# A change to a kernel

A Trainium2 kernel in raw Bass. Each change is traced through the code before it is run; then its result is given, and at the end why.

## The inputs

From the reference program:

~~~python
D_MODEL = 1024
BATCH = 1
SEQ = 512
DEPTH = 1
HEAD_DIM = 64
DIL_GROUPS = ((128, 1), (512, 4), (2048, 16))
DIL_HEADS_PER_GROUP = 4
N_DIL_HEADS = DIL_HEADS_PER_GROUP * len(DIL_GROUPS)
N_SB_HEADS = 8
DIL_WIDTH = N_DIL_HEADS * HEAD_DIM
DIL_OUT_WIDTH = DIL_HEADS_PER_GROUP * HEAD_DIM
SB_WIDTH = N_SB_HEADS * HEAD_DIM
D_FF = 4 * D_MODEL
BLOCK = 128
RMS_EPS = 1e-6
NEG_INF = -1e30
IN_COLS = 3 * DIL_WIDTH + 3 * SB_WIDTH + 2 * D_MODEL
SPLITS = (DIL_WIDTH, 2 * DIL_WIDTH, 3 * DIL_WIDTH,
          3 * DIL_WIDTH + SB_WIDTH, 3 * DIL_WIDTH + 2 * SB_WIDTH, 3 * DIL_WIDTH + 3 * SB_WIDTH,
          3 * DIL_WIDTH + 3 * SB_WIDTH + D_MODEL)
CHUNK = 64
N_META = 16
EPS = 1e-6
POOL_WIDTH = 512
POOL_GROUPS = 4
POOL_GROUP_DIM = POOL_WIDTH // POOL_GROUPS
POOL_WINDOWS = (2, 4, 8, 16)
GLA_HEADS = 4
GLA_DK = 64
GLA_DV = 128
GLA_KEY = GLA_HEADS * GLA_DK
GLA_VAL = GLA_HEADS * GLA_DV
GLA_GATE_RANK = 16
GLA_TAU = 16.0
D_FF_2 = 4 * D_MODEL
def setup_inputs(seed=0):
    out = dict(first_inputs(seed))
    for name, value in second_inputs(seed + 1).items():
        if name != "x":
            out[name + "_2"] = value
    return out
def setup_inputs(seed=0):
    import zlib
    import numpy as np
    out = dict(_drawn_inputs(seed))
    spreads = {}
    factors = {'norm_mix_g': 4.122,
     'b_gate': 8.0,
     'b_gate_2': 3.797,
     'gla_norm_2': 4.107,
     'norm_mlp_g': 4.287}
    for name, (base, spread) in spreads.items():
        noise = np.random.default_rng([zlib.crc32(name.encode()), seed]).standard_normal(out[name].shape)
        drawn = base * np.exp(spread * noise) if base else spread * noise
        out[name] = __import__('jax').numpy.asarray(drawn.astype(out[name].dtype))
    for name, factor in factors.items():
        out[name] = (out[name] * factor).astype(out[name].dtype)
    return out
~~~

## The kernel

This version passes the check below. Parts that the changes do not touch are left out, as marked.

~~~python
from contextlib import ExitStack
import concourse.bass as bass
from concourse import mybir
F32 = mybir.dt.float32
F32R = mybir.dt.float32r
I32 = mybir.dt.int32
U32 = mybir.dt.uint32
ALU = mybir.AluOpType
ACT = mybir.ActivationFunctionType
AX_X = mybir.AxisListType.X
P = 128
DM = 1024
KT = DM // P
S1 = 512
META = 16
S2 = META + S1
ONE, ALL, REAL = 1, 2, 3
HALF2 = S2 // 2
DH = 64
# ... lines 20 to 22 left out
NEG = -1.0e30
EPS = 1.0e-6
DILATIONS = (1, 4, 16)
SLOPES = [2.0 ** (-8.0 * (i + 1) / 12) for i in range(12)]
DIL_STEPS = 21
SB_STEPS = 38
CH, NCH = 64, 9
# ... lines 30 to 52 left out
def make_loads():
    loads, t = [], 0
    def add(name, at, kt, slabs):
# ... lines 56 to 58 left out
    def wide(name, base, tiles, kt=KT):
# ... lines 60 to 124 left out
def build(nc, d):
# ... lines 126 to 128 left out
    for p, (_, _, kt, n, t) in enumerate(loads):
# ... lines 130 to 143 left out
    with ctx:
        def sb(name, shape, dt=F32):
            return ctx.enter_context(nc.sbuf_tensor(name, shape, dt))
        def sem(name):
            return ctx.enter_context(nc.semaphore(name))
        X = sb("X", [P, KT, S2])
        Ah, Al = sb("Ah", [P, KT, S2], F32R), sb("Al", [P, KT, S2], F32R)
        Bh, Bl = sb("Bh", [P, KT, S2], F32R), sb("Bl", [P, KT, S2], F32R)
        raw = sb("raw", [P, 2, 2 * DM])
        wh, wl = sb("wh", [P, 2, DM], F32R), sb("wl", [P, 2, DM], F32R)
        F = sb("F", [P, 2, S2])
        SQ = sb("SQ", [P, 2, META + S2])
        SS, RS = sb("SS", [P, S2]), sb("RS", [P, S2])
        ident, ones = sb("ident", [P, P]), sb("ones", [P, P])
# ... lines 158 to 163 left out
        AR = 19456
        arena = sb("arena", [P, AR])
        ps = ctx.enter_context(nc.psum_tensor("ps", [P, 8, 512], F32))
        def region(at, *shape):
            n = 1
            for s in shape:
                n *= s
            assert at + n <= AR, (at, shape)
            v = arena[:, at:at + n]
            if len(shape) == 2:
# ... lines 174 to 184 stand in the diff
        qb, kb = region(1792, 4, 512), region(3840, 4, 512)
        Vnb = region(5888, 4, 512)
        GB = region(7936, 8, 512)
        Zs, Es, Cs = region(12032, 2, 512), region(13056, 2, 512), region(14080, 2, 512)
        PTb = region(512, 2, 512)
        onatb = SQ[:, 0, 0:512]
        vtb = region(512, 2, 512)
# ... lines 192 to 200 stand in the diff
        Kn = region(3328, 2, CH * 8)
        GB2 = region(0, 8, S1)
        Ed = region(4480, 2, S1)
        Qp, Kp = region(5504, 2, S1), region(6528, 2, S1)
        st = region(4480, 2, 8 * P)
# ... lines 206 to 224 left out
        wsum = SQ
# ... lines 226 to 229 left out
        params_in, gain_in = sem("params_in"), sem("gain_in")
        x_in = [sem(f"x_in{i}") for i in range(4)]
        w_landed = [sem("w_landed0"), sem("w_landed1")]
        hi_ready, lo_ready = sem("hi_ready"), sem("lo_ready")
        slab_done, evac_done = sem("slab_done"), sem("evac_done")
        f_ready, hi_split, act_ready = sem("f_ready"), sem("hi_split"), sem("act_ready")
        sq_ready, ss_done = sem("sq_ready"), sem("ss_done")
# ... lines 237 to 243 stand in the diff
        xt_psum, xt_copied, meta_psum, meta_copied = (
            sem("xt_psum"), sem("xt_copied"), sem("meta_psum"), sem("meta_copied"))
        vtrans_done, vnat_copied = sem("vtrans_done"), sem("vnat_copied")
        gate_done = sem("gate_done")
        scores_done, logits_done, max_done, negmax_ready, probs_ready = (
            sem("scores_done"), sem("logits_done"), sem("max_done"), sem("negmax_ready"), sem("probs_ready"))
        pt_psum, pt_copied, pv_done, rden_done, o_norm = (
            sem("pt_psum"), sem("pt_copied"), sem("pv_done"), sem("rden_done"), sem("o_norm"))
        oT_psum, oa_hi, oa_ready = sem("oT_psum"), sem("oa_hi"), sem("oa_ready")
        sb_scores, z_done, sb_abs, sb_exp, sb_ln = (
            sem("sb_scores"), sem("z_done"), sem("sb_abs"), sem("sb_exp"), sem("sb_ln"))
        sb_sp, sb_scan, sb_la, sb_probs = sem("sb_sp"), sem("sb_scan"), sem("sb_la"), sem("sb_probs")
        sb_pt_psum, sb_pt_copied, sb_pv = sem("sb_pt_psum"), sem("sb_pt_copied"), sem("sb_pv")
        ob_nat, obT_psum, ob_hi, ob_ready = sem("ob_nat"), sem("obT_psum"), sem("ob_hi"), sem("ob_ready")
        gain2_ready, meta_sum, meta_hi, meta_split = (
            sem("gain2_ready"), sem("meta_sum"), sem("meta_hi"), sem("meta_split"))
        sq2_ready, ss2_done, sqrt1_ready, ms1_step = (
            sem("sq2_ready"), sem("ss2_done"), sem("sqrt1_ready"), sem("ms1_step"))
        x_normed = sem("x_normed")
        zeros2_ready = sem("zeros2_ready")
        gu_psum, u_ready, u_abs, u_exp, u_ln, la_ready, bs_ready, ebe_ready = (
            sem("gu_psum"), sem("u_ready"), sem("u_abs"), sem("u_exp"), sem("u_ln"), sem("la_ready"),
            sem("bs_ready"), sem("ebe_ready"))
        vr_psum, vr_copied = sem("vr_psum"), sem("vr_copied")
        d_ready, d_abs, d_exp, qk_ready, mm_done, sc_done = (
            sem("d_ready"), sem("d_abs"), sem("d_exp"), sem("qk_ready"), sem("mm_done"), sem("sc_done"))
        kn_psum, kn_copied, kv_psum, st_done = sem("kn_psum"), sem("kn_copied"), sem("kv_psum"), sem("st_done")
        o_psum, o_copied, o_sq, o_stat, o_ms, o_sqrt, o_rstd, o_scaled = (
            sem("o_psum"), sem("o_copied"), sem("o_sq"), sem("o_stat"), sem("o_ms"), sem("o_sqrt"),
            sem("o_rstd"), sem("o_scaled"))
        win_done = sem("win_done")
        silu_tanh, silu_done = sem("silu_tanh"), sem("silu_done")
        y_ready, y_psum, y_copied, y_low, y_high, out_done = (
            sem("y_ready"), sem("y_psum"), sem("y_copied"), sem("y_low"), sem("y_high"), sem("out_done"))
        def dense_psum(t, kind):
            if kind == ONE:
                return ps[:, t % 2, :]
            bank = 2 * ((t + 1) % 2)
            if kind == REAL:
                return ps[:, bank, :]
            return ps[:, bank:bank + 2, 0:HALF2]
# ... lines 285 to 293 left out
        def raw_half(p_slot, half, kt, n):
            return raw[:, p_slot, 0:kt * n * P].rearrange("p (k n) -> p k n", k=kt)[
                :, :, half * P:(half + 1) * P]
        def raw_slab(t):
            p, half, kt, n = slab[t]
# ... lines 299 to 312 stand in the diff
            b = LEVELS[l] if l < len(LEVELS) else CH
            at = b // 2 - 1 if l < len(LEVELS) else CH - 1
            v = bS[:, j, c0 * CH:(c0 + 8) * CH].rearrange("p (a b) -> p a b", b=b)
            return v, v[:, :, at:at + 1].to_broadcast([P, S1 // b, b]), b
        U_DIAG, U_END, U_START = 2 * len(LEVELS), 2 * len(LEVELS) + 2, 2 * len(LEVELS) + 4
        def exp_no(y):
            return y if y < U_DIAG else y - 2
        NORMED, HIDDEN = {ONE: (Bh, Bl), REAL: (Ah, Al)}, {ONE: (Ah, Al), REAL: (Bh, Bl)}
        MLPS = {ONE: (T_MLP, N_HID, first_mlp), REAL: (T2_MLP, N2_HID, second_mlp)}
        block = ctx.enter_context(nc.Block())
        @block.sync
        def _(sp):
            def load_x(i):
                at = slice(i * 256, (i + 1) * 256)
                sp.dma_start(xnat[:, :, at], d["x"][0].rearrange("(a p) d -> p a d", p=P)[:, :, at])\
                  .then_inc(x_in[i], 16)
            def params():
                row = 0
                for name, n in (("norm_mlp_g", 8), ("norm_final_g", 8), ("norm_mix_2", 8),
                                ("norm_ffn_2", 8), ("norm_final_2", 8), ("b_gate", 16), ("b_gate_2", 2),
                                ("pool_scale_2", 4), ("gla_norm_2", 4)):
                    v = d[name] if len(d[name].shape) == 1 else d[name][0]
# ... lines 335 to 345 left out
            def mlp_loads(which, w1, w2):
                t0, _, p0 = MLPS[which]
                with sp.Fori(0, CHUNKS - 1) as c:
                    for i in range(8):
                        sp.wait_ge(lo_ready, t0 + 16 * c + 2 * i - 2)
                        if i < 4:
                            src = w1[:, bass.ds(c * DM + i * 256, 256)]
                        else:
                            src = w2[bass.ds(c * DM, DM), (i - 4) * 256:(i - 3) * 256]
# ... lines 355 to 367 left out
            mlp_loads(ONE, d["w_mlp_in"][0], d["w_mlp_out"][0])
# ... lines 369 to 379 left out
        def _(pool):
            step = 0
            def after(ins):
                nonlocal step
                step += 1
                ins.then_inc(pool_step, 1)
                pool.wait_ge(pool_step, step)
            after(pool.memset(ident[:, :], 0.0))
# ... lines 388 to 394 stand in the diff
            def add_squares(norm, kind):
                w = width(kind)
                if norm >= 1:
                    pool.wait_ge(stat_done, norm)
                for m in range(KT - 1):
                    f = 8 * norm + m
                    pool.wait_ge(sq_ready, f + 1)
                    if m == 0:
                        pool.tensor_copy(SS[:, 0:w], SQ[:, f % 2, 0:w]).then_inc(ss_done, 1)
                    else:
# ... lines 405 to 418 stand in the diff
                    v = masks[64 * h:64 * h + 64, i, :].rearrange("p (a b) -> p a b", b=b)
                    after(pool.affine_select(out=v, in_=v, compare_op=ALU.is_ge, fill=0.0, base=0,
                                             pattern=[[-b, CH // b], [0, b]], channel_multiplier=1))
                    after(pool.affine_select(out=v, in_=v, compare_op=ALU.is_ge, fill=0.0, base=b - 1,
                                             pattern=[[b, CH // b], [0, b]], channel_multiplier=-1))
            add_squares(1, ONE)
# ... lines 425 to 428 left out
            after(pool.memset(reset, 1.0))
# ... lines 430 to 432 left out
            pool.tensor_tensor(gain2, vecT[:, G_FIN:G_FIN + KT], g2, ALU.mult)
            pool.tensor_tensor(meta2, X[:, :, 0:META], g2.unsqueeze(2).to_broadcast([P, KT, META]), ALU.mult)\
                .then_inc(gain2_ready, 1)
            after(pool.tensor_tensor(msq, X[:, :, 0:META], X[:, :, 0:META], ALU.mult))
            after(pool.tensor_tensor(msq[:, 0:4, :], msq[:, 0:4, :], msq[:, 4:8, :], ALU.add))
            after(pool.tensor_tensor(msq[:, 0:2, :], msq[:, 0:2, :], msq[:, 2:4, :], ALU.add))
            pool.tensor_tensor(SS2[:, 0:META], msq[:, 0, :], msq[:, 1, :], ALU.add).then_inc(meta_sum, 1)
            pool.wait_ge(stat_done, 2)
            for m in range(KT - 1):
                f = 16 + m
                pool.wait_ge(sq_ready, f + 1)
                if m == 0:
                    pool.tensor_copy(SS[:, 0:S1], SQ[:, f % 2, 0:S1]).then_inc(ss_done, 1)
                else:
                    pool.wait_ge(ss_done, f)
                    pool.tensor_tensor(SS[:, 0:S1], SS[:, 0:S1], SQ[:, f % 2, 0:S1], ALU.add).then_inc(ss_done, 1)
# ... lines 449 to 455 left out
            done = 0
            for g in range(4):
                pool.wait_ge(evac_done, T2_A + g + 1)
# ... lines 459 to 463 left out
                for k in range(g + 1):
# ... lines 465 to 470 left out
                    pool.wait_ge(win_done, done)
# ... lines 472 to 475 left out
        def _(act):
            def convert(t):
# ... lines 478 to 482 left out
                if t >= 2:
                    act.wait_ge(slab_done, t - 1)
                act.activation(w_slab(wh, t % 2, kt), raw_slab(t), ACT.Copy).then_inc(hi_ready, 1)
            def split(n, dst, src):
                act.wait_ge(f_ready, staged(n))
                act.activation(dst, src, ACT.Copy).then_inc(hi_split, 1)
            def square(norm, m, kind):
# ... lines 490 to 492 left out
                src = X[:, m, S2 - width(kind):S2]
                act.activation(SQ[:, f % 2, 0:width(kind)], src, ACT.Square).then_inc(sq_ready, 1)
            def feed(norm, n, m, col, kind, dst=None, ready=None):
# ... lines 496 to 499 left out
                act.activation((Ah if dst is None else dst)[:, m, 0:width(kind)], X[:, m, S2 - width(kind):S2],
                               ACT.Copy, scale=vecT[:, col + m:col + m + 1]).then_inc(hi_split, 1)
                if m < KT - 1:
                    square(norm, m, kind)
            def stats(norm):
                act.wait_ge(ms_ready, norm + 1)
                act.activation(RS[:, 0:S1], RS[:, 0:S1], ACT.Sqrt).then_inc(sqrt_ready, 1)
            def gate(t, g, col=None):
                act.wait_ge(evac_done, t + 1)
                act.activation(g, g, ACT.Tanh, bias=halfb[:, col:col + 1] if col is not None else 0.0,
                               scale=0.5).then_inc(gate_done, 1)
            def mlp_chunk(which, c, last):
                t0, n0, p0 = MLPS[which]
                w = width(which)
                for j in range(16):
                    t = t0 + j
                    def weights():
                        if last and j >= 14:
                            convert(t + 16 * c + 2)
                        else:
# ... lines 520 to 522 left out
                            act.wait_ge(slab_done, t + 16 * c + 1)
# ... lines 524 to 531 left out
                    elif last:
                        m = j - 8
                        act.wait_ge(evac_done, t + 16 * c + 1)
                        square(2 if which == ONE else 4, m, which)
                        if which == ONE:
# ... lines 537 to 545 left out
                            if m == 0:
                                act.activation(Bh[:, :, 0:META], meta2, ACT.Copy).then_inc(meta_hi, 1)
# ... lines 548 to 563 left out
            for m in range(KT):
                feed(0, N_MIX + m, m, G_MIX, ONE, ready=lambda: act.wait_ge(xt_copied, m + 1))
# ... lines 566 to 570 left out
            def v_copy(i, dst):
                act.wait_ge(vtrans_done, i + 1)
                act.activation(dst, ps[:, 6 + i % 2, :].rearrange("p (a b) -> p a b", a=4), ACT.Copy)\
                   .then_inc(vnat_copied, 1)
            for t in range(T_QKV_A + 3, T_GATE_A):
                convert(t + 1)
                if t == T_QKV_A + 9:
                    act.wait_ge(vec_ready, 1)
                    act.activation(halfb[:, :], vecT[:, B_GATE:B_GATE + 16], ACT.Copy, scale=0.5)\
                       .then_inc(halfb_ready, 1)
                if t >= T_QKV_A + 14:
                    v_copy(t - 14, Vna[:, :, (t - 14) * P:(t - 13) * P])
            for i in (4, 5):
# ... lines 584 to 605 stand in the diff
                elif u % 2 == 0:
                    convert(T_GATE_A + u // 2 + 1)
                if u >= 8 and u % 4 == 0:
                    oa_hi_copy(u // 4 - 2)
                if 0 <= u - 2 < 16:
# ... lines 611 to 637 left out
            def sb_copy(w):
# ... lines 639 to 642 left out
                act.activation(PTb[:, w % 2, 0:nk], ps[:, 4 + w % 2, 0:nk], ACT.Copy).then_inc(sb_pt_copied, 1)
            def sb_out(n):
# ... lines 645 to 647 left out
                act.activation(onatb, ps[:, 6, :], ACT.Copy).then_inc(ob_nat, 1)
            def ob_hi_copy(n):
                act.wait_ge(obT_psum, n + 1)
                act.activation(Bh[:, 2:6, n * P:(n + 1) * P],
                               ps[:, 7, :].rearrange("p (a b) -> p a b", a=4), ACT.Copy).then_inc(ob_hi, 1)
# ... lines 653 to 678 left out
            for m in range(KT):
                if m >= 1:
                    convert(T_OUT + m + 1)
                feed(1, N_MLP + m, m, G_MLP, ONE, Bh, lambda: act.wait_ge(evac_done, T_OUT + m + 1))
# ... lines 683 to 798 left out
        def _(dve):
# ... lines 800 to 809 left out
            def add_square(norm, m, kind):
# ... lines 811 to 814 left out
                dve.tensor_tensor(SS[:, 0:w], SS[:, 0:w], SQ[:, f % 2, 0:w], ALU.add).then_inc(ss_done, 1)
            def feed(norm, n, m, col, kind, hi=None, lo=None):
# ... lines 817 to 821 left out
                dve.scalar_tensor_tensor(out=lo[:, m, 0:w], in0=X[:, m, S2 - w:S2], scalar=vecT[:, col + m:col + m + 1],
                                         in1=hi[:, m, 0:w], op0=ALU.mult, op1=ALU.subtract).then_inc(act_ready, 1)
            def stats(norm):
                dve.wait_ge(stat_done, norm + 1)
                dve.tensor_scalar(RS[:, 0:S1], ps[:, 7, :], 1.0 / DM, EPS, ALU.mult, ALU.add).then_inc(ms_ready, 1)
                dve.wait_ge(sqrt_ready, norm + 1)
                dve.reciprocal(RS[:, 0:S1], RS[:, 0:S1]).then_inc(rstd_ready, 1)
                dve.wait_ge(rstd_ready, norm + 1)
            def scaled(t, dst, kind, rows=P):
                scale = RS[0:rows, META:S2] if kind == REAL else RS[0:rows, 0:width(kind)]
                dve.wait_ge(slab_done, t + 1)
                dve.tensor_tensor(tokens(dst, kind), dense_psum(t, kind)[0:rows], tokens(scale, kind), ALU.mult)\
                   .then_inc(evac_done, 1)
            def gated(t, no, g, dst, kind):
                dve.wait_ge(slab_done, t + 1)
                dve.wait_ge(gate_done, no + 1)
                dve.scalar_tensor_tensor(out=dst, in0=g, scalar=1.0, in1=dense_psum(t, kind),
                                         op0=ALU.add, op1=ALU.mult).then_inc(evac_done, 1)
            def add_half(t, m, kind):
                dve.wait_ge(slab_done, t + 1)
                x = X[:, m, META:S2]
                dve.scalar_tensor_tensor(out=x, in0=dense_psum(t, kind), scalar=0.5, in1=x,
                                         op0=ALU.mult, op1=ALU.add).then_inc(evac_done, 1)
            def add_residual(t, ps_t, m, kind):
                dve.wait_ge(slab_done, t + 1)
                dve.tensor_tensor(X[:, m, META:S2], X[:, m, META:S2], dense_psum(ps_t, kind), ALU.add)\
                   .then_inc(evac_done, 1)
            def mlp_chunk(which, c, last):
                t0, n0, p0 = MLPS[which]
                w = width(which)
                for j in range(16):
                    t = t0 + j
                    def weights():
                        if last and j >= 14:
                            convert(t + 16 * c + 2)
                        else:
                            dve.wait_ge(hi_ready, t + 16 * c + 3)
                            dve.tensor_tensor(w_slab(wl, t % 2, KT), raw_half((p0 + (j + 2) // 2) % 2, j % 2, KT, 2),
                                              w_slab(wh, t % 2, KT), ALU.subtract).then_inc(lo_ready, 1)
                    if j < 7:
                        weights()
                    if j < 8:
                        f = F[:, (n0 + j) % 2, 0:w]
                        dve.wait_ge(slab_done, t + 16 * c + 1)
                        dve.tensor_tensor(f, dense_psum(t, which), RS[:, 0:w], ALU.mult).then_inc(evac_done, 1)
                        dve.wait_ge(evac_done, t + 16 * c + 1)
# ... lines 868 to 872 left out
                    else:
                        add_residual(t + 16 * c, t, j - 8, which)
                        if last:
                            m = j - 8
                            if m == KT - 1:
                                add_square(2 if which == ONE else 4, m, which)
                            if which == ONE:
                                if m == KT - 1:
# ... lines 881 to 883 left out
                                    dve.tensor_tensor(SS2[:, META:S2], SS2[:, META:S2], SQ2[:, m % 2, :], ALU.add)\
                                       .then_inc(ss2_done, 1)
                                dve.wait_ge(hi_split, N2_MIX + m + 1)
                                dve.scalar_tensor_tensor(out=Bl[:, m, META:S2], in0=X[:, m, META:S2],
                                                         scalar=gain2[:, m:m + 1], in1=Bh[:, m, META:S2],
                                                         op0=ALU.mult, op1=ALU.subtract).then_inc(act_ready, 1)
                                if m == 0:
                                    dve.wait_ge(meta_hi, 1)
                                    dve.tensor_tensor(Bl[:, :, 0:META], meta2, Bh[:, :, 0:META], ALU.subtract)\
                                       .then_inc(meta_split, 1)
                    if j >= 7:
                        weights()
            def mlp(which):
                with dve.Fori(0, CHUNKS - 1) as c:
# ... lines 898 to 913 stand in the diff
                dve.tensor_copy(X[:, :, 0:META], ps[:, 4, 0:KT * META].rearrange("p (a b) -> p a b", a=KT))\
                   .then_inc(meta_copied, 1)
                dve.wait_ge(vec_ready, 1)
            dve.wait_ge(gain_psum, 1)
            dve.tensor_copy(vecT[:, G_MIX:G_MIX + KT], ps[:, 5, 0:KT]).then_inc(gain_ready, 1)
            dve.wait_ge(gain_ready, 1)
            for m in range(KT):
                dve.wait_ge(xt_psum, m + 1)
                dve.tensor_copy(X[:, m, META:S2], ps[:, (2, 3, 6, 7)[m % 4], :]).then_inc(xt_copied, 1)
                if m >= 1:
                    feed(0, N_MIX + m - 1, m - 1, G_MIX, ONE)
# ... lines 925 to 982 stand in the diff
                    dve.wait_ge(scores_done, 16)
                if i >= 10:
                    dve.wait_ge(vtrans_done, 6 + i - 9)
                scaled(t, qb[:, i, :] if i < 4 else kb[:, i - 4, :] if i < 8 else vtb[:, i % 2, :], ONE)
            for u in range(DIL_STEPS):
# ... lines 988 to 991 left out
                elif u % 2 == 0 and u >= 2:
                    scaled(T_GATE_A + u // 2 - 1, GA[:, u // 2 - 1, :], ONE)
# ... lines 994 to 997 left out
                if u >= 8 and u % 4 == 0:
                    oa_lo(u // 4 - 2)
# ... lines 1000 to 1005 left out
            def sb_z(w):
# ... lines 1007 to 1011 left out
                dve.scalar_tensor_tensor(out=Zs[:, w % 2, 0:nk], in0=ps[:, 2 + w % 2, 0:nk], scalar=0.125,
                                         in1=SBM[:, 512 - nk:512], op0=ALU.mult, op1=ALU.add).then_inc(z_done, 1)
            def sb_log_a(w):
# ... lines 1015 to 1022 left out
                dve.tensor_tensor_scan(c[:, ::-1], ones[:, 0:1].to_broadcast([P, nk]), e[:, ::-1], 0.0,
                                       ALU.mult, ALU.add).then_inc(sb_scan, 1)
                dve.wait_ge(sb_scan, w + 1)
                dve.tensor_tensor(c, z, c, ALU.subtract).then_inc(sb_la, 1)
            def merge_a(m):
                gated(T_UP_A + m, m, GA[:, m, :], GA[:, m, :], ONE)
            def ob_lo(n):
                dve.wait_ge(ob_hi, n + 1)
                dve.tensor_tensor(Bl[:, 2:6, n * P:(n + 1) * P], ps[:, 7, :].rearrange("p (a b) -> p a b", a=4),
                                  Bh[:, 2:6, n * P:(n + 1) * P], ALU.subtract).then_inc(ob_ready, 1)
# ... lines 1033 to 1050 left out
            for m in range(KT):
# ... lines 1052 to 1057 left out
                dve.wait_ge(evac_done, t + 1)
                dve.tensor_tensor(f, f, GA[:, m, :], ALU.add).then_inc(f_ready, 1)
# ... lines 1060 to 1152 left out
            def job(what):
# ... lines 1154 to 1198 left out
                elif kind == "unit_mm":
# ... lines 1200 to 1204 left out
                    src = ps[:, 4 + 2 * j, :]
# ... lines 1206 to 1213 left out
                elif kind == "kv":
# ... lines 1215 to 1219 left out
                    for c in range(8):
                        kv = flat(4 + 2 * j)[:, c * P:(c + 1) * P]
                        dst = st[:, j, c * P:(c + 1) * P]
                        if c == 0:
                            ins = dve.tensor_copy(dst, kv)
                        else:
                            ins = dve.scalar_tensor_tensor(out=dst, in0=st[:, j, (c - 1) * P:c * P],
# ... lines 1227 to 1305 left out
        def _(pe):
# ... lines 1307 to 1323 left out
            def slab_start(t):
                pe.wait_ge(lo_ready, t + 1)
                if t >= 2:
                    pe.wait_ge(evac_done, t - 1)
            def full_slab(t, Oh, Ol, o0, kind, ready=None, col0=0):
                kt = slab[t][2]
                slab_start(t)
                products(t, t % 2, kt, Oh, Ol, o0, kind, 0, kt, ready, col0).then_inc(slab_done, 1)
# ... lines 1332 to 1336 left out
            def slab_with_stats(t, ops, kind, ready, sums):
# ... lines 1338 to 1340 left out
                products(t, t % 2, KT, *ops, 0, kind, KT // 2, KT, ready).then_inc(slab_done, 1)
            def mlp_chunk(which, c, last):
                t0, n0, _ = MLPS[which]
                for j in range(1, 16 if last else 17):
                    t = t0 + j
                    pe.wait_ge(lo_ready, t + 16 * c + 1)
                    pe.wait_ge(evac_done, t + 16 * c - 1)
# ... lines 1348 to 1352 left out
                    products(t, t % 2, KT, *ops, 0, which, 0, KT, ready).then_inc(slab_done, 1)
# ... lines 1354 to 1378 left out
            def turn_vectors():
                pe.wait_ge(params_in, 16 * 11)
                pe.wait_ge(gain_ready, 1)
                pe.transpose(ps[:, 5, 0:G_MIX], vrow[0:G_MIX, :], ident[0:G_MIX, 0:G_MIX]).then_inc(vec_psum, 1)
# ... lines 1383 to 1386 left out
            pe.wait_ge(consts_ready, 2)
            pe.wait_ge(gain_in, 16)
            pe.transpose(ps[:, 5, 0:KT], grow[0:KT, :], ident[0:KT, 0:KT]).then_inc(gain_psum, 1)
            for m in range(KT):
                turn_x(m)
            for k in range(KT + 2):
                for t, kk in ((0, k), (1, k - 2)):
                    if kk == 0:
                        slab_start(t)
                    if 0 <= kk < KT:
                        mm = products(t, t, KT, Ah, Al, 0, ONE, kk, kk + 1, split_ready(N_MIX))
                        if kk == KT - 1:
                            mm.then_inc(slab_done, 1)
            def v_turn(i, src):
                if i >= 2:
                    pe.wait_ge(vnat_copied, i - 1)
                for a in range(4):
                    mm = pe.transpose(ps[:, 6 + i % 2, a * P:(a + 1) * P], src[:, a * P:(a + 1) * P], ident[:, :])
                mm.then_inc(vtrans_done, 1)
            stats(0)
            for t in range(2, T_GATE_A):
                full_slab(t, Ah, Al, 0, ONE)
                if t == 3:
                    turn_vectors()
                if t >= 13:
                    pe.wait_ge(evac_done, t)
                    if t == 13:
# ... lines 1414 to 1463 stand in the diff
                if u < 16:
                    t = T_GATE_A + u // 2
                    if u % 2 == 0:
                        slab_start(t)
                    mm = products(t, t % 2, KT, Ah, Al, 0, ONE, 4 * (u % 2), 4 * (u % 2) + 4)
                    if u % 2:
                        mm.then_inc(slab_done, 1)
                    if u == 0:
                        pe.wait_ge(evac_done, T_GATE_A)
                        v_turn(5, vt[:, 1, :])
                else:
                    full_slab(T_QKV_B + u - 16, Ah, Al, 0, ONE)
# ... lines 1476 to 1486 stand in the diff
                full_slab(t, Ah, Al, 0, ONE)
# ... lines 1488 to 1493 stand in the diff
                b = DH * (h % 2)
                if w >= 2:
                    pe.wait_ge(z_done, w - 1)
                pe.matmul(ps[:, 2 + w % 2, 0:(n + 1) * P], qb[b:b + DH, h // 2, n * P:(n + 1) * P],
                          kb[b:b + DH, h // 2, 0:(n + 1) * P], start=True, stop=True).then_inc(sb_scores, 1)
            def sb_turn(w):
# ... lines 1500 to 1502 left out
                for i in range(w // 8 + 1):
                    mm = pe.transpose(ps[:, 4 + w % 2, i * P:(i + 1) * P], Cs[:, w % 2, i * P:(i + 1) * P], ident[:, :])
                mm.then_inc(sb_pt_psum, 1)
            def sb_pv_mm(w):
# ... lines 1507 to 1512 left out
                for i in range(n + 1):
                    mm = pe.matmul(ps[:, 6, h * DH:(h + 1) * DH], PTb[:, w % 2, i * P:(i + 1) * P],
                                   Vnb[:, i, h * DH:(h + 1) * DH], start=(i == 0), stop=(i == n))
# ... lines 1516 to 1523 left out
            for i in range(SB_STEPS):
                if i < 32:
# ... lines 1526 to 1529 left out
                    if i % 4 == 3:
                        mm.then_inc(slab_done, 1)
                    if i == 0:
                        pe.wait_ge(evac_done, T_GATE_B)
                        v_turn(9, vtb[:, 1, :])
                else:
                    if i == 32:
                        pe.wait_ge(oa_ready, 4)
# ... lines 1538 to 1562 left out
            def job(what):
                kind = what[0]
                if kind == "gate_up":
                    pe.wait_ge(evac_done, T2_LR + 1)
# ... lines 1567 to 1572 left out
                elif kind == "v_rows":
                    h = what[1]
                    beta = 64 * (h % 2)
                    pe.wait_ge(evac_done, T2_V + h + 1)
                    for g, (c0, nc_) in enumerate(((0, 4), (4, 4), (8, 1))):
# ... lines 1578 to 1582 left out
                        for i in range(nc_):
                            c = c0 + i
                            dst = ps[beta:beta + 64, 5 + 2 * (x % 2), i * P:(i + 1) * P]
# ... lines 1586 to 1591 left out
                elif kind == "unit_mm":
# ... lines 1593 to 1599 left out
                    if y < U_END:
                        Q, K = (Qp, Kp) if l < U_DIAG // 2 else (q2, k2)
                        k0 = 0 if l < U_DIAG // 2 else CH
# ... lines 1603 to 1697 left out
~~~

## The check

Each version is built for the chip and then run in the instruction-level simulator with its race detector on. The run must end, and the outputs must be finite and agree with the reference within bounds. A version can fail by a data race, a semaphore race, a deadlock, NaN or inf, wrong values, a read of memory that it has not written, or a refusal by the build. The simulator fills memory that was never written with NaN and refuses most reads of bytes that still belong to an earlier tile.

## Change 1, to the kernel above

~~~diff
--- before.py
+++ after.py
@@ -174,11 +174,12 @@
                 v = v.rearrange("p (a b) -> p a b", a=shape[0])
             return v
         SBM = region(0, 512)
-        D0, D1, D2 = region(512, 256), region(768, 512), region(1280, 512)
+        D0 = region(512, 256)
+        D12 = region(768, 1024).rearrange("p (j g x) -> p j g x", j=4, g=2)
         qa, ka = region(1792, 6, 512), region(4864, 6, 512)
         Vna = region(7936, 4, 768)
-        Lg = region(11008, 2, 1280)
-        PT = region(13568, 10, 128)
+        Lg = region(11008, 2, 512)
+        PT = region(13568, 2, 512)
         onat = [region(14848, 256), region(19200, 256)]
         vt = region(13568, 2, 512)
         GA = region(15104, 8, 512)
@@ -192,9 +193,11 @@
         xnat = region(1792, 4, 1024)
         mnat = region(5888, 1024)
         vrow, grow = region(6912, 128), region(7040, 128)
-        DI = arena[:, 11008:11520].bitcast(I32)
-        DM4 = arena[:, 11520:12032].bitcast(I32)
-        PEN = region(12032, 512)
+        DI0 = arena[:, 11008:11264].bitcast(I32)
+        DI4 = arena[:, 11264:11392].bitcast(I32)
+        DM4 = arena[:, 11392:11520].bitcast(I32)
+        PEN, PEN2 = region(11520, 256), region(11776, 256)
+        E1, E4 = region(12032, 128), region(12160, 128)
         k2, q2 = region(0, 2, PADL), region(1152, 2, S1)
         bS = region(2176, 2, PADL)
         la = region(3328, 2, PADL)
@@ -237,7 +240,7 @@
         stat_done, ms_ready, sqrt_ready, rstd_ready = (
             sem("stat_done"), sem("ms_ready"), sem("sqrt_ready"), sem("rstd_ready"))
         consts_ready, pool_step = sem("consts_ready"), sem("pool_step")
-        di_ready, dist_step, dist_raw = sem("di_ready"), sem("dist_step"), sem("dist_raw")
+        di_ready, dist_step = sem("di_ready"), sem("dist_step")
         bias_ready = sem("bias_ready")
         gain_psum, gain_ready, late_scaled = sem("gain_psum"), sem("gain_ready"), sem("late_scaled")
         vec_psum, vec_ready, halfb_ready = sem("vec_psum"), sem("vec_ready"), sem("halfb_ready")
@@ -299,14 +302,17 @@
             return raw_half(p % 2, half, kt, n)
         def w_slab(w, slot, kt):
             return w[:, slot, 0:kt * P].rearrange("p (k n) -> p k n", k=kt)
-        def dil_groups(n):
-            nb0 = 1 if n == 0 else 2
-            return [(P * (n + 1 - nb0), nb0, 0), (0, n + 1, nb0 * P), (0, n + 1, (nb0 + n + 1) * P)]
-        def pt_blocks(u, g):
-            if u % 2 == 0:
-                return PT[:, (0, 2, 6)[g]:(2, 6, 10)[g], :]
-            v = (SQ[:, 0, 0:2 * P], F[:, 0, 0:4 * P], F[:, 1, 0:4 * P])[g]
-            return v.rearrange("p (a b) -> p a b", b=P)
+        def by_block(ap):
+            return ap.rearrange("p (n c r) -> p n r c", n=4, c=4)
+        def by_class(ap):
+            return ap.rearrange("p (c i) -> p i c", c=4)
+        oT_view = ps[:, 6, 0:256].rearrange("p (a c r) -> p a c r", a=2, c=4)
+        def oa_view(t, n):
+            return t[:, 0:2, n * P:(n + 1) * P].rearrange("p a (r c) -> p a c r", c=4)
+        def dil_unit(u):
+            n, j = 3 - u // 4, u % 4
+            nb, w = 1 if n == 0 else 2, 32 * (n + 1)
+            return n, j, nb, w, nb * P
         def level_ref(y):
             l, j = y // 2, y % 2
             c0 = 1 if l < len(LEVELS) else 0
@@ -388,7 +394,13 @@
             pool.memset(ones[:, :], 1.0).then_inc(consts_ready, 1)
             pool.affine_select(out=ident[:, :], in_=ident[:, :], compare_op=ALU.not_equal, fill=1.0, base=0,
                                pattern=[[-1, P]], channel_multiplier=1).then_inc(consts_ready, 1)
-            pool.iota(DI, pattern=[[-1, 512]], base=384, channel_multiplier=1).then_inc(di_ready, 1)
+            pool.wait_ge(consts_ready, 2)
+            for c in range(4):
+                rows = slice(32 * c, 32 * c + 32)
+                pool.iota(DI0[rows, :], pattern=[[-1, 256]], base=P + c, channel_multiplier=4).then_inc(di_ready, 1)
+                pool.wait_ge(di_ready, 2 * c + 1)
+                pool.iota(DI4[rows, :], pattern=[[-1, 128]], base=96, channel_multiplier=1).then_inc(di_ready, 1)
+                pool.wait_ge(di_ready, 2 * c + 2)
             after(pool.memset(SBM, 0.0))
             pool.affine_select(out=SBM, in_=SBM, compare_op=ALU.is_gt, fill=NEG, base=384,
                                pattern=[[-1, 512]], channel_multiplier=1).then_inc(bias_ready, 1)
@@ -405,14 +417,6 @@
                         pool.wait_ge(ss_done, f)
                         pool.tensor_tensor(SS[:, 0:w], SS[:, 0:w], SQ[:, f % 2, 0:w], ALU.add).then_inc(ss_done, 1)
             add_squares(0, ONE)
-            pool.wait_ge(dist_raw, 3)
-            for dist, base, n in ((D1, 384, 512), (D2, 384, 512)):
-                pool.affine_select(out=dist, in_=dist, compare_op=ALU.is_ge, fill=NEG, base=base,
-                                   pattern=[[-1, n]], channel_multiplier=1).then_inc(bias_ready, 1)
-            after(pool.affine_select(out=D0, in_=D0, compare_op=ALU.is_ge, fill=NEG, base=128,
-                                     pattern=[[-1, 256]], channel_multiplier=1))
-            pool.affine_select(out=D0, in_=D0, compare_op=ALU.is_ge, fill=NEG, base=0,
-                               pattern=[[1, 256]], channel_multiplier=-1).then_inc(bias_ready, 1)
             after(pool.memset(masks[:, :, :], 1.0))
             for i, b in enumerate((32, 16, 8, 4, 2, 1)):
                 for h in range(2):
@@ -584,22 +588,21 @@
                 v_copy(i, Vna[:, :, i * P:(i + 1) * P])
             act.wait_ge(halfb_ready, 1)
             def dil_exp(u):
-                ncol = sum(g[1] for g in dil_groups(u // 4)) * P
+                _, _, _, w, c1 = dil_unit(u)
+                ncol = c1 + 2 * w
                 act.wait_ge(negmax_ready, u + 1)
                 act.activation(Lg[:, u % 2, 0:ncol], Lg[:, u % 2, 0:ncol], ACT.Exp, bias=stat[:, 1, u:u + 1],
                                scale=0.125, accum_out=stat[:, 2, u:u + 1]).then_inc(probs_ready, 1)
             def dil_copy(u):
+                c1 = dil_unit(u)[4]
+                act.wait_ge(pt_psum, u + 1)
                 if u >= 2:
                     act.wait_ge(pv_done, u - 1)
-                for g, (_, nb, col) in enumerate(dil_groups(u // 4)):
-                    act.wait_ge(pt_psum, 3 * u + g + 1)
-                    act.activation(pt_blocks(u, g)[:, 0:nb, :],
-                                   ps[:, 5 + (3 * u + g) % 2, 0:nb * P].rearrange("p (a b) -> p a b", a=nb), ACT.Copy)\
-                       .then_inc(pt_copied, 1)
-            def oa_hi_copy(n):
-                act.wait_ge(oT_psum, n + 1)
-                act.activation(Bh[:, 0:2, n * P:(n + 1) * P],
-                               ps[:, 7, 256:512].rearrange("p (a b) -> p a b", a=2), ACT.Copy).then_inc(oa_hi, 1)
+                act.activation(PT[:, u % 2, 0:c1 + 2 * P], ps[:, 4 + u % 2, 0:c1 + 2 * P], ACT.Copy)\
+                   .then_inc(pt_copied, 1)
+            def oa_hi_copy(k):
+                act.wait_ge(oT_psum, k + 1)
+                act.activation(oa_view(Bh, 3 - k), oT_view, ACT.Copy).then_inc(oa_hi, 1)
             for u in range(DIL_STEPS):
                 if u >= 16:
                     convert(T_QKV_B + u - 16 + 1)
@@ -898,16 +901,27 @@
                     mlp_chunk(which, c, False)
                 mlp_chunk(which, CHUNKS - 1, True)
             def vectors_and_distances():
-                dve.wait_ge(di_ready, 1)
-                for i, (dist, dil) in enumerate(((D1, 4), (D2, 16))):
-                    dve.tensor_scalar(DM4, DI, dil - 1, None, ALU.bitwise_and).then_inc(dist_step, 1)
-                    dve.wait_ge(dist_step, 2 * i + 1)
-                    dve.tensor_scalar(PEN, DM4, 0.0, NEG, ALU.is_gt, ALU.mult).then_inc(dist_step, 1)
-                    dve.wait_ge(dist_step, 2 * i + 2)
-                    dve.scalar_tensor_tensor(out=dist, in0=DI, scalar=-1.0, in1=PEN, op0=ALU.mult, op1=ALU.add)\
-                       .then_inc(dist_raw, 1)
-                    dve.wait_ge(dist_raw, i + 1)
-                dve.tensor_scalar(D0, DI[:, 256:512], -1.0, None, ALU.mult).then_inc(dist_raw, 1)
+                dve.wait_ge(di_ready, 8)
+                dve.tensor_scalar(PEN, DI0, 0.0, NEG, ALU.is_lt, ALU.mult).then_inc(dist_step, 1)
+                dve.tensor_scalar(PEN2, DI0, float(P), NEG, ALU.is_gt, ALU.mult).then_inc(dist_step, 1)
+                dve.wait_ge(dist_step, 2)
+                dve.scalar_tensor_tensor(out=PEN, in0=DI0, scalar=-1.0, in1=PEN, op0=ALU.mult, op1=ALU.add)\
+                   .then_inc(dist_step, 1)
+                dve.wait_ge(dist_step, 3)
+                dve.tensor_tensor(D0, PEN, PEN2, ALU.add).then_inc(bias_ready, 1)
+                dve.tensor_scalar(E1, DI4, 0.0, NEG, ALU.is_lt, ALU.mult).then_inc(dist_step, 1)
+                dve.tensor_scalar(DM4, DI4, 3, None, ALU.bitwise_and).then_inc(dist_step, 1)
+                dve.wait_ge(dist_step, 5)
+                dve.tensor_scalar(E4, DM4, 0.0, NEG, ALU.is_gt, ALU.mult).then_inc(dist_step, 1)
+                dve.scalar_tensor_tensor(out=E1, in0=DI4, scalar=-4.0, in1=E1, op0=ALU.mult, op1=ALU.add)\
+                   .then_inc(dist_step, 1)
+                dve.wait_ge(dist_step, 7)
+                dve.tensor_tensor(E4, E4, E1, ALU.add).then_inc(dist_step, 1)
+                dve.wait_ge(dist_step, 8)
+                for j in range(4):
+                    for g in range(2):
+                        dve.tensor_scalar(D12[:, j, g, :], (E1, E4)[g], 8.0 * SLOPES[4 * (g + 1) + j], None, ALU.mult)\
+                           .then_inc(bias_ready, 1)
                 dve.wait_ge(vec_psum, 1)
                 dve.tensor_copy(vecT[:, 0:G_MIX], ps[:, 5, 0:G_MIX]).then_inc(vec_ready, 1)
                 dve.wait_ge(meta_psum, 1)
@@ -925,58 +939,64 @@
                 if m in (3, 5):
                     convert(m // 2 - 1)
             feed(0, N_MIX + KT - 1, KT - 1, G_MIX, ONE)
-            def qkv_a(t):
+            def qkv_a(t, src):
                 i = t - T_QKV_A
                 if i >= 14:
                     dve.wait_ge(vtrans_done, i - 13)
-                return qa[:, i, :] if i < 6 else ka[:, i - 6, :] if i < 12 else vt[:, i % 2, :]
+                dst = qa[:, i, :] if i < 6 else ka[:, i - 6, :] if i < 12 else vt[:, i % 2, :]
+                if i < 6:
+                    return by_block(dst), src.rearrange("p (n r c) -> p n r c", n=4, c=4)
+                if i in (6, 7, 12, 13):
+                    return dst, src
+                return by_class(dst), src.rearrange("p (i c) -> p i c", c=4)
             for t in (0, 1):
                 dve.wait_ge(slab_done, t + 1)
-                dve.tensor_copy(qkv_a(t), dense_psum(t, ONE)).then_inc(evac_done, 1)
+                dve.tensor_copy(*qkv_a(t, dense_psum(t, ONE))).then_inc(evac_done, 1)
                 convert(t + 2)
             stats(0)
             for t in (0, 1):
-                dve.tensor_tensor(qkv_a(t), qkv_a(t), RS[:, 0:S1], ALU.mult).then_inc(late_scaled, 1)
+                q, r = qkv_a(t, RS[:, 0:S1])
+                dve.tensor_tensor(q, q, r, ALU.mult).then_inc(late_scaled, 1)
             for t in range(T_QKV_A + 3, T_GATE_A + 1):
-                scaled(t - 1, qkv_a(t - 1), ONE)
+                dve.wait_ge(slab_done, t)
+                dst, src = qkv_a(t - 1, dense_psum(t - 1, ONE))
+                dve.tensor_tensor(dst, src, qkv_a(t - 1, RS[:, 0:S1])[1], ALU.mult).then_inc(evac_done, 1)
                 if t < T_GATE_A:
                     convert(t + 1)
                 if t == T_QKV_A + 7:
                     vectors_and_distances()
             def dil_softmax(u):
-                n, j = u // 4, u % 4
-                groups = dil_groups(n)
+                n, j, nb, w, c1 = dil_unit(u)
                 dve.wait_ge(scores_done, u + 1)
                 if u >= 2:
-                    dve.wait_ge(pt_psum, 3 * (u - 1))
-                for g, (k0, nb, col) in enumerate(groups):
-                    dist = (D0, D1, D2)[g]
-                    w = nb * P
-                    dve.scalar_tensor_tensor(out=Lg[:, u % 2, col:col + w], in0=dist[:, dist.shape[1] - w:],
-                                             scalar=8.0 * SLOPES[4 * g + j], in1=ps[:, 2 + g, 0:w],
-                                             op0=ALU.mult, op1=ALU.add).then_inc(logits_done, 1)
-                dve.wait_ge(logits_done, 3 * u + 3)
-                ncol = sum(g[1] for g in groups) * P
+                    dve.wait_ge(pt_psum, u - 1)
+                dve.scalar_tensor_tensor(out=Lg[:, u % 2, 0:c1], in0=D0[:, 256 - c1:256], scalar=8.0 * SLOPES[j],
+                                         in1=ps[:, 2 + u % 2, 0:c1], op0=ALU.mult, op1=ALU.add)\
+                   .then_inc(logits_done, 1)
+                dve.tensor_tensor(Lg[:, u % 2, c1:c1 + 2 * w].rearrange("p (g x) -> p g x", g=2),
+                                  ps[:, 2 + u % 2, c1:c1 + 2 * w].rearrange("p (g x) -> p g x", g=2),
+                                  D12[:, j, :, P - w:P], ALU.add).then_inc(logits_done, 1)
+                dve.wait_ge(logits_done, 2 * u + 2)
+                ncol = c1 + 2 * w
                 dve.tensor_reduce(stat[:, 0, u:u + 1], Lg[:, u % 2, 0:ncol], AX_X, ALU.max).then_inc(max_done, 1)
                 dve.wait_ge(max_done, u + 1)
                 dve.tensor_scalar(stat[:, 1, u:u + 1], stat[:, 0, u:u + 1], -0.125, None, ALU.mult)\
                    .then_inc(negmax_ready, 1)
             def dil_norm(u):
-                n, j = u // 4, u % 4
+                k, j = u // 4, u % 4
                 dve.wait_ge(probs_ready, u + 1)
                 dve.reciprocal(stat[:, 3, u:u + 1], stat[:, 2, u:u + 1]).then_inc(rden_done, 1)
                 dve.wait_ge(rden_done, u + 1)
                 dve.wait_ge(pv_done, u + 1)
-                if j == 0 and n >= 2:
-                    dve.wait_ge(oT_psum, n - 1)
-                dve.tensor_scalar(onat[n % 2][:, j * DH:(j + 1) * DH], ps[:, 7, j * DH:(j + 1) * DH],
+                if j == 0 and k >= 2:
+                    dve.wait_ge(oT_psum, k - 1)
+                dve.tensor_scalar(onat[k % 2][:, j * DH:(j + 1) * DH], ps[:, 7, j * DH:(j + 1) * DH],
                                   stat[:, 3, u:u + 1], None, ALU.mult).then_inc(o_norm, 1)
-            def oa_lo(n):
-                dve.wait_ge(oa_hi, n + 1)
-                dve.tensor_tensor(Bl[:, 0:2, n * P:(n + 1) * P],
-                                  ps[:, 7, 256:512].rearrange("p (a b) -> p a b", a=2),
-                                  Bh[:, 0:2, n * P:(n + 1) * P], ALU.subtract).then_inc(oa_ready, 1)
-            dve.wait_ge(bias_ready, 4)
+            def oa_lo(k):
+                dve.wait_ge(oa_hi, k + 1)
+                dve.tensor_tensor(oa_view(Bl, 3 - k), oT_view, oa_view(Bh, 3 - k), ALU.subtract)\
+                   .then_inc(oa_ready, 1)
+            dve.wait_ge(bias_ready, 10)
             def qkv_b(t):
                 i = t - T_QKV_B
                 if i == 0:
@@ -1414,50 +1434,55 @@
                         pe.wait_ge(ms_ready, 1)
                     v_turn(t - 13, vt[:, (t - 1) % 2, :])
             def dil_scores(u):
-                n, j = u // 4, u % 4
-                if u >= 1:
-                    pe.wait_ge(logits_done, 3 * u)
-                for g, (k0, nb, _) in enumerate(dil_groups(n)):
-                    head = 4 * g + j
-                    b = DH * (head % 2)
-                    mm = pe.matmul(ps[:, 2 + g, 0:nb * P], qa[b:b + DH, head // 2, n * P:(n + 1) * P],
-                                   ka[b:b + DH, head // 2, k0:k0 + nb * P], start=True, stop=True)
+                n, j, nb, w, c1 = dil_unit(u)
+                b = DH * (j % 2)
+                if u >= 2:
+                    pe.wait_ge(logits_done, 2 * (u - 1))
+                pe.matmul(ps[:, 2 + u % 2, 0:c1], qa[b:b + DH, j // 2, n * P:(n + 1) * P],
+                          ka[b:b + DH, j // 2, (n + 1 - nb) * P:(n + 1) * P], start=True, stop=True)
+                for g in (1, 2):
+                    i, col = 2 * g + j // 2, c1 + (g - 1) * w
+                    for c in range(4):
+                        mm = pe.matmul(ps[32 * c:32 * c + 32, 2 + u % 2, col:col + w],
+                                       qa[b:b + DH, i, n * P + 32 * c:n * P + 32 * c + 32],
+                                       ka[b:b + DH, i, c * P:c * P + w], start=True, stop=True)
                 mm.then_inc(scores_done, 1)
-            def dil_turn(u, which):
+            def dil_turn(u):
+                n, j, nb, w, c1 = dil_unit(u)
                 pe.wait_ge(probs_ready, u + 1)
-                for g in which:
-                    _, nb, col = dil_groups(u // 4)[g]
-                    if 3 * u + g >= 2:
-                        pe.wait_ge(pt_copied, 3 * u + g - 1)
-                    for i in range(nb):
-                        mm = pe.transpose(ps[:, 5 + (3 * u + g) % 2, i * P:(i + 1) * P],
-                                          Lg[:, u % 2, col + i * P:col + (i + 1) * P], ident[:, :])
-                    mm.then_inc(pt_psum, 1)
+                if u >= 2:
+                    pe.wait_ge(pt_copied, u - 1)
+                for i in range(nb):
+                    pe.transpose(ps[:, 4 + u % 2, i * P:(i + 1) * P], Lg[:, u % 2, i * P:(i + 1) * P], ident[:, :])
+                for g in range(2):
+                    mm = pe.transpose(ps[0:w, 4 + u % 2, c1 + g * P:c1 + (g + 1) * P],
+                                      Lg[:, u % 2, c1 + g * w:c1 + (g + 1) * w], ident[:, :])
+                mm.then_inc(pt_psum, 1)
             def dil_pv(u):
-                n, j = u // 4, u % 4
-                pe.wait_ge(pt_copied, 3 * u + 3)
+                n, j, nb, w, c1 = dil_unit(u)
+                pe.wait_ge(pt_copied, u + 1)
                 if u == 0:
                     pe.wait_ge(vnat_copied, 6)
                 if u >= 1:
                     pe.wait_ge(o_norm, u)
-                if u >= 5 and u % 4 == 1:
-                    pe.wait_ge(oa_ready, u // 4)
-                groups = dil_groups(n)
-                total = sum(g[1] for g in groups)
-                done = 0
-                for g, (k0, nb, col) in enumerate(groups):
-                    head = 4 * g + j
-                    for i in range(nb):
-                        mm = pe.matmul(ps[:, 7, j * DH:(j + 1) * DH], pt_blocks(u, g)[:, i, :],
-                                       Vna[:, k0 // P + i, head * DH:(head + 1) * DH],
-                                       start=(done == 0), stop=(done == total - 1))
-                        done += 1
+                for i in range(nb):
+                    pe.matmul(ps[:, 7, j * DH:(j + 1) * DH], PT[:, u % 2, i * P:(i + 1) * P],
+                              Vna[:, n + 1 - nb + i, j * DH:(j + 1) * DH], start=(i == 0), stop=False,
+                              skip_group_check=True)
+                for g in (1, 2):
+                    head, col = 4 * g + j, c1 + (g - 1) * P
+                    for c in range(4):
+                        mm = pe.matmul(ps[32 * c:32 * c + 32, 7, j * DH:(j + 1) * DH],
+                                       PT[0:w, u % 2, col + 32 * c:col + 32 * c + 32],
+                                       Vna[0:w, c, head * DH:(head + 1) * DH], start=False, stop=(g == 2),
+                                       skip_group_check=True)
                 mm.then_inc(pv_done, 1)
-            def oa_turn(n):
-                pe.wait_ge(o_norm, min(4 * n + 5, 16))
+            def oa_turn(k):
+                pe.wait_ge(o_norm, 4 * k + 4)
+                if k >= 1:
+                    pe.wait_ge(oa_ready, k)
                 for i in range(2):
-                    mm = pe.transpose(ps[:, 7, 256 + i * P:256 + (i + 1) * P], onat[n % 2][:, i * P:(i + 1) * P],
-                                      ident[:, :])
+                    mm = pe.transpose(ps[:, 6, i * P:(i + 1) * P], onat[k % 2][:, i * P:(i + 1) * P], ident[:, :])
                 mm.then_inc(oT_psum, 1)
             pe.wait_ge(late_scaled, 2)
             for u in range(DIL_STEPS):
@@ -1476,11 +1501,9 @@
                 if u >= 8 and u % 4 == 0:
                     oa_turn(u // 4 - 2)
                 if 0 <= u - 2 < 16:
-                    dil_turn(u - 2, (0, 1))
+                    dil_turn(u - 2)
                 if 0 <= u - 3 < 16:
                     dil_pv(u - 3)
-                if 0 <= u - 2 < 16:
-                    dil_turn(u - 2, (2,))
                 if u < 16:
                     dil_scores(u)
             for t in range(T_QKV_B + DIL_STEPS - 16, T_GATE_B):
@@ -1488,6 +1511,8 @@
                 i = t - T_QKV_B - 9
                 if i >= 0:
                     pe.wait_ge(evac_done, t)
+                    if i == 0:
+                        pe.wait_ge(oa_ready, 4)
                     v_turn(6 + i, vtb[:, i % 2, :])
             def sb_scores_mm(w):
                 n, h = w // 8, w % 8
~~~

### Trace

1. Hunks in diff order.
   - Regions: D12 (768..1792) replaces D1/D2. Lg becomes 2x512, PT becomes 2x512, and DI0/DI4/DM4/PEN/PEN2/E1/E4 sit in 11008..12288.
   - dist_raw is removed. New views are by_block, by_class, oT_view (bank 6), oa_view and dil_unit (n descends 3..0).
   - Pool: eight iotas, with the three masking selects removed.
   - Act: dil_copy makes one copy per unit and oa_hi_copy moves to bank 6.
   - DVE: biases are built there, with permuted evacuation, softmax, norm and oa_lo.
   - PE: scores in banks 2/3, turns in 4/5, PV in 7, oT in 6, and a wait on oa_ready 4 before v_turn(6).

2. Regions. Lg ends at 11008+1024 = 12032. PT ends at 13568+1024 = 14592, below onat[0] at 14848. PT overlays vt. Could dil_copy(0) overwrite vt before v_turn(5) reads it? Act runs `for i in (4, 5)` v_copy before the loop, and v_copy waits `vtrans_done, i + 1` = 6. Closed. Lg overlays DI0..PEN2, whose readers are DVE ops finished before `bias_ready, 10` passes on DVE. D12 ends at 1792, where qa starts.

3. Iota and bias values. Row 32c+r holds query 4r+c of the block. DI0 = 128+c+4r-x, the distance to key x of two blocks. For n=0, `D0[:, 256 - c1:256]` starts at x=128, giving 4r+c-y. The old selects kept distances 0..128; the new penalties are `is_lt` 0 and `is_gt` 128, the same set. DI4 = 96+r-x, and with `P - w:P` and w=32(n+1), x = 96-32n+i gives 32n+r-i, the class distance. Bias is -4 times that; `& 3` on it equals dilation 16. Channel index relative to the slice start matches the use in the masks' affine_select with base 0 at rows 64h. Scaling by 8*SLOPES[4(g+1)+j] leaves penalties of at least 3e28 in magnitude and no overflow.

4. Counts. dist_step: PEN 1, PEN2 2, wait 2; PEN 3, wait 3; E1 4, DM4 5, wait 5; E4 6, E1 7, wait 7; E4 8, wait 8. Every read-after-write on DVE has a wait, which the Trainium skill's VectorE page requires even on one engine. bias_ready is SBM 1 + D0 1 + D12 8 = 10, all increments, so no other mix meets the wait. di_ready totals 8, as waited.

5. Evacuation. by_block puts token 128n+4r+c at 128n+32c+r for all six q tiles. by_class puts token 4i+c at 128c+i for k tiles 8..11 and v tiles 14..17, which are heads 4..11. Tiles 6, 7, 12, 13 stay natural for heads 0..3. Source and destination views are [P,4,32,4] or [P,128,4], at most three free dimensions, which a 3-D pattern holds. The late scaling uses the same permutation for RS. qkv_a is called twice for a v tile, which only repeats a wait.

6. Scores. Unit 0: n=3, j=0, nb=2, w=128, c1=256, total 512 columns, one bank. Unit 7: n=2, j=3, w=96, total 448. Unit 15: n=0, c1=128, w=32, total 192. Head pair index 2g+j//2 and base 64(j%2) agree with head 4g+j. Do row tiles collide in one bank? All matmuls of a unit share one row base, and the next unit uses the other bank; only column tiles 32c differ, which the PSUM page of the Trainium skill permits. Rewriting the bank waits `logits_done, 2 * (u - 1)`: at u=2 that is 2, unit 0 complete.

7. Softmax and turns. Lg slot reuse at u=2 waits pt_psum 1, turn 0. dil_turn at u=2 waits pt_copied 1. dil_copy at u=2 waits pv_done 1 for PT. Banks 4/5 held meta and vector transposes, both read by DVE before the chain that leads to probs_ready.

8. Unwritten reads. dil_copy reads all partitions of columns 0:c1+256, yet turns for n<3 write only `ps[0:w, ...]`. Is that stale or never written? Units 0 and 1 have w=128, c1=256 and fill all 512 columns on every partition of banks 4 and 5. Later copies find finite old data, and dil_pv reads only `PT[0:w, ...]`. The descending n closes this.

9. PV accumulation. The first matmul starts on 128 partitions of bank 7, columns 64j..64j+63, setting bits in all four quadrants. The later ones, start=False at 32c, add onto set bits. The start clears bits of other j columns, but those sums are finished, as `o_norm, u` was waited. Unit 15 uses one start matmul then eight with K=32. Operands both begin at partition 0, and class c uses Vna[0:w, c], matching by_class. The K=128 matmul covers the rows the smaller ones use, so no disjoint row tiles run in the bank together.

10. oa. oa_turn(k) waits o_norm 4k+4, all four heads in onat[k%2]. The old extra unit protected bank 7, which is no longer shared. Bank 6 rewrite waits oa_ready k; Act reads after oT_psum and DVE after oa_hi. v_turn(4)'s copy out of bank 6 precedes, through `vnat_copied, 6` in dil_pv(0). onat reuse at k=2 waits oT_psum 1. oa_view sends column 32c+r to token 128n+4r+c with n=3-k, undoing the permutation.

11. After the loop, v_turn(6) writes bank 6 after oa_ready 4. DVE's last oa_lo is at u=20, inside its loop, so no cycle is seen. v_turn(7) uses bank 7, where o_norm 16 was already waited by oa_turn(3).

12. Progress of the pipeline: at step u PE runs turn(u-2), pv(u-3), scores(u). pv(u-3) needs copy(u-3), whose turn ran one step before; turn(u-2) needs copy(u-4). The new waits in `dil_scores`, `dil_turn` and `dil_pv` are equal to or looser than the old. The exact Act and DVE placement of copy and norm calls is left out.

13. The removed pool wait on dist_raw preceded `masks` memset. The allocation of masks is left out; the printed lines show no overlay that depended on it.

14. Weighing: no step leads to a fault. The riskiest new access is the full-partition copy of partly written banks 4/5, closed by `n = 3 - u // 4` making the first units full. Residual risk lies in the left-out masks placement and in 32-wide tiles with K=96. The forecast is a pass.

Verdict before the run: it passes the check (chance of passing: 83 in 100).

### Result

The version passed the check. It also gave the right result on a Trainium2 chip.

## Why change 1 passed

A near version failed with a data race:

~~~text
RaceCondition: Serialization hazard (Pool instruction with Q7 core 2 writing SBUF partitions 32-47 then Pool instruction with Q7 core 0 writing SBUF partitions 32-47): the earlier instruction is Pool instruction #8 and engine Pool is only synchronized with Pool instructions through #5 when the current instruction issues; two Q7 cores both reading, or both writing, the same 16 SBUF partitions at the same time can corrupt data and hang the Pool engine (seen on trn2 hardware). Make the Pool engine wait for the earlier instruction's completion before it issues the current one.
Earlier instruction:
[cut]
~~~

From that version to this one:

~~~diff
--- before.py
+++ after.py
@@ -395,8 +395,11 @@
             pool.affine_select(out=ident[:, :], in_=ident[:, :], compare_op=ALU.not_equal, fill=1.0, base=0,
                                pattern=[[-1, P]], channel_multiplier=1).then_inc(consts_ready, 1)
+            pool.wait_ge(consts_ready, 2)
             for c in range(4):
                 rows = slice(32 * c, 32 * c + 32)
                 pool.iota(DI0[rows, :], pattern=[[-1, 256]], base=P + c, channel_multiplier=4).then_inc(di_ready, 1)
+                pool.wait_ge(di_ready, 2 * c + 1)
                 pool.iota(DI4[rows, :], pattern=[[-1, 128]], base=96, channel_multiplier=1).then_inc(di_ready, 1)
+                pool.wait_ge(di_ready, 2 * c + 2)
             after(pool.memset(SBM, 0.0))
             pool.affine_select(out=SBM, in_=SBM, compare_op=ALU.is_gt, fill=NEG, base=384,
~~~

The easiest break is on Pool. The old `iota(DI, ...)` and the instructions around it start at partition 0, so each partition keeps its core. The new iotas write `rows = slice(32 * c, 32 * c + 32)`. Cores are counted from the operand's start, so at c=1 core 0 writes partitions 32-47, which core 2 writes in a full-width instruction. The deciding rule, from the message: Pool must wait for the earlier instruction before another core writes the same 16 partitions. The Trainium skill's GPSIMD page adds that consecutive Pool instructions are no barrier between cores.

The near version's message fits this: core 2, then core 0, on 32-47, with Pool #8 not yet waited for. The pair is likely a full-width `consts_ready` writer, such as the `ident` select, and the c=1 iota. `pool.wait_ge(consts_ready, 2)` closes it.

The mirror hazard is an iota at c=1 followed by the `SBM` memset, where core 2 again writes 32-47. The last `pool.wait_ge(di_ready, 2 * c + 2)`, value 8, closes it. Iotas of different c touch disjoint rows, and the two of one c share a start. Removing only one of these waits was not run.

The trace in hindsight. The passing forecast was right, but the riskiest place was never tested. Step 4 checks "di_ready totals 8, as waited" without asking which Q7 core writes which partitions. Step 14 names the bank 4/5 copy instead; that copy does close, since units 0 and 1 fill 512 columns.

Step 1's "three masking selects removed" is right for the calls as written; D1, D2 and two on D0 make four executed. Step 8 is too narrow: for n<3 the turns write only `ps[0:w, ...]` in the two class blocks, while the first `nb` blocks are written on all partitions, and `dil_pv` reads those blocks of `PT` on all partitions too.

Steps 12 and 13 rest on left-out lines: Act and DVE placement, and the allocation of `masks`. The simulator and chip passes settle no fault there in this version; they do not show which line would be needed.

To carry over. When a full-width Pool instruction is split into instructions starting at other partitions, map cores from each operand's start and check that Pool waits for completion both before the first shifted instruction and before the next full-width one.
